# A change to a kernel

A Trainium2 kernel in raw Bass. Each change is traced through the code before it is run; then its result is given, and at the end why.

## The inputs

From the reference program:

~~~python
D_MODEL = 1024
BATCH = 1
SEQ = 256
DEPTH = 1
DEC_BATCH = 8
DEC_SEQ = 4
PAST_LEN = 2048
PAGE_SIZE = 128
POOL_WINDOWS = (2, 4, 8, 16)
POOL_GROUPS = 4
POOL_GROUP_DIM = D_MODEL // 8
D_POOL = POOL_GROUPS * POOL_GROUP_DIM
POOL_BUF = 16 - 1
RET_HEADS = 4
RET_DK = D_MODEL // 8
RET_DV = D_MODEL // 4
D_RET_K = RET_HEADS * RET_DK
D_RET_V = RET_HEADS * RET_DV
RET_CHUNK = 128
ROPE_BASE = 10000.0
IN_WIDTHS = (D_POOL, D_RET_K, D_RET_K, D_RET_V, D_RET_V, D_MODEL, D_MODEL)
D_IN = D_POOL + 2 * D_RET_K + 2 * D_RET_V + 2 * D_MODEL
N_EXPERTS = 64
TOP_K = 8
N_GROUPS = 8
TOPK_GROUPS = 4
D_EXPERT = D_MODEL // 4
ROUTED_SCALE = 2.5
N_MOD = 6
EPS = 1e-6
kernel_name = "hybrid_pool_retention_moe_decode_step"
_drawn_inputs = setup_inputs
def setup_inputs(seed: int = 0) -> dict:
    key = jax.random.key(seed)
    ks = jax.random.split(key, 32)
    nrm = jax.random.normal
    f32 = jnp.float32
    inp = {
        "x_prompt": nrm(ks[0], (BATCH, SEQ, D_MODEL), f32),
        "x_sample": nrm(ks[1], (DEC_BATCH, DEC_SEQ, D_MODEL), f32),
        "c_prompt": nrm(ks[2], (BATCH, D_MODEL), f32),
        "c_sample": nrm(ks[3], (DEC_BATCH, D_MODEL), f32),
        "state_pool": nrm(ks[4], (DEPTH, DEC_BATCH, POOL_BUF, D_POOL), f32),
        "state_ret": 0.5 * nrm(ks[5], (DEPTH, DEC_BATCH, RET_HEADS, RET_DK, RET_DV), f32),
        "w_ada": 0.5 * D_MODEL ** -0.5 * nrm(ks[6], (DEPTH, D_MODEL, N_MOD * D_MODEL), f32),
        "b_ada": 0.01 * nrm(ks[7], (DEPTH, N_MOD * D_MODEL), f32),
        "g_norm1": 1.0 + 0.01 * nrm(ks[8], (DEPTH, D_MODEL), f32),
        "w_in": D_MODEL ** -0.5 * nrm(ks[9], (DEPTH, D_MODEL, D_IN), f32),
        "w_pool_group": POOL_GROUP_DIM ** -0.5 * nrm(ks[10], (DEPTH, POOL_GROUPS, POOL_GROUP_DIM, POOL_GROUP_DIM), f32),
        "pool_scale": 1.0 + 0.1 * nrm(ks[11], (DEPTH, D_POOL), f32),
        "w_branch_pool": D_POOL ** -0.5 * nrm(ks[12], (DEPTH, D_POOL, D_MODEL), f32),
        "w_branch_ret": D_RET_V ** -0.5 * nrm(ks[13], (DEPTH, D_RET_V, D_MODEL), f32),
        "w_out": D_MODEL ** -0.5 * nrm(ks[14], (DEPTH, D_MODEL, D_MODEL), f32),
        "g_norm2": 1.0 + 0.01 * nrm(ks[15], (DEPTH, D_MODEL), f32),
        "w_router": D_MODEL ** -0.5 * nrm(ks[16], (DEPTH, D_MODEL, N_EXPERTS), f32),
        "b_router": 0.01 * nrm(ks[17], (DEPTH, N_EXPERTS), f32),
        "w_exp_gate": D_MODEL ** -0.5 * nrm(ks[18], (DEPTH, N_EXPERTS, D_MODEL, D_EXPERT), f32),
        "w_exp_up": D_MODEL ** -0.5 * nrm(ks[19], (DEPTH, N_EXPERTS, D_MODEL, D_EXPERT), f32),
        "w_exp_down": D_EXPERT ** -0.5 * nrm(ks[20], (DEPTH, N_EXPERTS, D_EXPERT, D_MODEL), f32),
        "w_sh_gate": D_MODEL ** -0.5 * nrm(ks[21], (DEPTH, D_MODEL, D_EXPERT), f32),
        "w_sh_up": D_MODEL ** -0.5 * nrm(ks[22], (DEPTH, D_MODEL, D_EXPERT), f32),
        "w_sh_down": D_EXPERT ** -0.5 * nrm(ks[23], (DEPTH, D_EXPERT, D_MODEL), f32),
        "g_final": 1.0 + 0.01 * nrm(ks[24], (D_MODEL,), f32),
    }
    return inp
def setup_inputs(seed=0):
    import zlib
    import numpy as np
    out = dict(_drawn_inputs(seed))
    spreads = {}
    factors = {}
    for name, (base, spread) in spreads.items():
        noise = np.random.default_rng([zlib.crc32(name.encode()), seed]).standard_normal(out[name].shape)
        drawn = base * np.exp(spread * noise) if base else spread * noise
        out[name] = __import__('jax').numpy.asarray(drawn.astype(out[name].dtype))
    for name, factor in factors.items():
        out[name] = (out[name] * factor).astype(out[name].dtype)
    return out
~~~

## The kernel

This version passes the check below. Parts that the changes do not touch are left out, as marked.

~~~python
from contextlib import ExitStack
import numpy as np
import concourse.bass as bass
from concourse import mybir
ALU = mybir.AluOpType
ACT = mybir.ActivationFunctionType
F32 = mybir.dt.float32
F32R = mybir.dt.float32r
I32 = mybir.dt.int32
AX_X = mybir.AxisListType.X
P = 128
D = 1024
KD = D // P
SEQ, DEC_B, DEC_L = 256, 8, 4
NS = DEC_B * DEC_L
T = SEQ + NS
TOK = [(0, P), (P, P), (SEQ, NS)]
PAST = 2048
WINDOWS = (2, 4, 8, 16)
PB = 15
G = 4
DV = 256
CHUNK = 128
NMOD = 6
NSEQ = 1 + DEC_B
CQ = 32
AC = 4 * 512
E = 64
NG, EG = 8, 8
DE = 256
SCALE_OUT = 2.5
EPS = 1e-6
BC = 512
RING = 3
LOW = -1e30
C_ID, C_SWAP, C_ONES = 0, P, 2 * P
C_COS = 3 * P
C_SIN = C_COS + T
C_INTRA = C_SIN + T
C_QDEC = C_INTRA + G * P
C_INTRAS = C_QDEC + G * (CHUNK + NS)
C_ICNT = C_INTRAS + G * NS
C_KDEC = C_ICNT + G * 16
C_KDECS = C_KDEC + G
C_ROWB = C_KDECS + G
C_UP = C_ROWB + DEC_B
C_SLOT = C_UP + P
C_ENUM = C_SLOT + P
C_OVER = C_ENUM + 1
C_FULL = C_OVER + 40
C_QUAD = C_FULL + 4
C_TIE = C_QUAD + 9
C_TIECOL = C_TIE + E
C_RANK = C_TIECOL + 1
C_CAP = C_RANK + E
NC_COLS = C_TIE
NC_ALL = C_CAP + E
C = 64
KEY0 = 1000.0
FIXED = 4
N_LH = 7
HEAVY = N_LH + 1
LIGHT = 4 * N_LH
MID = E - FIXED - HEAVY - LIGHT
F_LH = FIXED
F_H = F_LH + 5 * N_LH
F_M = F_H + 1
UNIT = {"light": (4, 32), "mid": (2, 64), "heavy": (1, 128)}
MAX_OVER = 36
NCH = E + 40
MIN_Q, MAX_Q = MID // 4, (MID + MAX_OVER) // 4
Z_U, Z_Q, Z_K, Z_G, Z_A, Z_B = 0, 4, 8, 12, 20, 28
NZ = 36
V_ADA, V_G1, V_G2, V_GF, V_PS = 0, 48, 56, 64, 72
NV = 76
def entry_ranks():
    r = np.zeros(E)
    r[0:FIXED] = np.arange(FIXED)
    heavy, mid, light = FIXED, FIXED + HEAVY, FIXED + HEAVY + MID
    for t in range(N_LH):
        r[F_LH + 5 * t:F_LH + 5 * t + 4] = light + 4 * t + np.arange(4)
        r[F_LH + 5 * t + 4] = heavy + t
    r[F_H] = heavy + N_LH
    r[F_M:E] = mid + np.arange(MID)
    return r
def entry_caps(r):
    cap = np.full(E, 64.0)
    cap[(r >= FIXED) & (r < FIXED + HEAVY)] = 128.0
    cap[r >= E - LIGHT] = 32.0
    return cap
def log_decays():
    f = np.float32
    return np.log(f(1.0) - np.power(f(2.0), f(-5.0) - np.arange(G, dtype=f))).astype(f)
def shape_constants():
# ... lines 95 to 100 left out
    pos = np.concatenate([np.arange(SEQ), np.tile(PAST + np.arange(DEC_L), DEC_B)]).astype(f)
# ... lines 102 to 132 left out
def bcast(ap, at, n):
    wide = ap.unsqueeze(at)
    shape = list(wide.shape)
    shape[at] = n
    return wide.broadcast_to(shape)
def build(nc, consts, x_prompt, x_sample, c_prompt, c_sample, state_pool, state_ret, w_ada, b_ada, g_norm1,
# ... lines 139 to 144 left out
    with ExitStack() as ctx:
        def sb(name, shape):
            return ctx.enter_context(nc.sbuf_tensor(name, shape, F32))
        def sb_r(name, shape):
            return ctx.enter_context(nc.sbuf_tensor(name, shape, F32R))
        def sem(name):
            return ctx.enter_context(nc.semaphore(name))
        xT = sb("xT", [P, KD, T])
        hT = sb("hT", [P, KD, T])
        cst = sb("cst", [P, NC_COLS])
# ... lines 155 to 163 left out
        def mb(name, shape):
            return mixer.enter_context(nc.sbuf_tensor(name, shape, F32))
        ring = mb("ring", [P, RING, KD * BC])
        split = ExitStack()
        t_hi, t_lo = ([split.enter_context(nc.sbuf_tensor(f"t_{name}{j}", [P, KD, P], F32R)) for j in range(4)]
                      for name in ("hi", "lo"))
        x_hi = split.enter_context(nc.sbuf_tensor("x_hi", [P, KD, T], F32R))
        x_lo = split.enter_context(nc.sbuf_tensor("x_lo", [P, KD, T], F32R))
        split.close()
        S = mb("S", [P, G, DEC_B, DV])
        scratch = mb("scratch", [P, 5100])
        v = mb("v", [P, 3, D])
        zT = mb("zT", [P, NZ, T])
# ... lines 177 to 193 left out
        sh_gu = shared.enter_context(nc.sbuf_tensor("sh_gu", [P, 2, KD, DE], F32))
        sh_dn = shared.enter_context(nc.sbuf_tensor("sh_dn", [P, 2, D], F32))
# ... lines 196 to 213 left out
        ids = ctx.enter_context(nc.sbuf_tensor("ids", [1, NCH], I32))
        nquads = ctx.enter_context(nc.sbuf_tensor("nquads", [1, 2], I32))
        routing = ExitStack()
        def rb(name, shape):
            return routing.enter_context(nc.sbuf_tensor(name, shape, F32))
# ... lines 219 to 233 left out
        ident = cst[:, C_ID:C_ID + P]
# ... lines 235 to 239 left out
        vrow = scratch[:, 3072:3072 + P]
        crow = scratch[0:NSEQ, 3200:3200 + D]
        prow = sT[:, :, :].rearrange("p u t -> p (u t)")[0:DEC_B * PB, 0:G * P]
        LP, LS = SEQ + PB, DEC_L + PB
        PW = G * LP + G * DEC_B * LS
# ... lines 245 to 252 left out
        bank = [ctx.enter_context(nc.psum_tensor(f"bank{i}", [P, 512], F32)) for i in range(8)]
# ... lines 254 to 256 left out
            def __init__(self):
                self.n = 0
            def take(self, k=1):
                a = self.n
                self.n += k
                return a if k == 1 else range(a, a + k)
        def bk(ringno, n):
            return ringno * 4 + n % 4
        def fill_wait(pe, r, n, more=0):
            if isinstance(more, int) and n + 4 * more < 4:
                return
            pe.wait_ge(free[bk(r, n)], n // 4 + more)
        def read_wait(eng, r, n, more=0):
            eng.wait_ge(ready[bk(r, n)], n // 4 + 1 + more)
        def drain_wait(eng, r, n, more=0):
            eng.wait_ge(free[bk(r, n)], n // 4 + 1 + more)
        Z, Y = Tiles(), Tiles()
        z_x = Z.take(KD)
        z_vec = Z.take()
        z_n1 = Z.take()
        z_ara = [Z.take()]
        y_moda = [Y.take()]
        z_vt = Z.take(8)
        z_uqk = Z.take(12)
        z_swap = Z.take(8)
        z_v = Z.take(6)
        z_pool = Z.take()
# ... lines 284 to 305 left out
        Z_END, Y_END = Z.n, Y.n
# ... lines 307 to 309 left out
            def __init__(self):
                self.n = 0
                self.count = [0] * 8
            def on(self, b):
                self.count[b] += 1
                return b, self.count[b] - 1
            def take(self, k=1):
                got = [self.on((self.n + j) % 8) for j in range(k)]
                self.n += k
                return got[0] if k == 1 else got
        M = Fills()
# ... lines 321 to 335 left out
        B_GU, B_T, B_C = 0, 1, 2
        B_RING = (3, 4, 5, 6, 7)
# ... lines 338 to 357 left out
            def ring(self, k):
                got = [M.on(B_RING[(Turn.spin + j) % 5]) for j in range(k)]
                Turn.spin += k
                return got
            def entry_of(self, s):
                return self.entry + sum(UNIT[k][0] for k in self.kinds[:s])
            def follow(self, last):
                self.a_before, self.c_before = last.a, [last.c[-1], *self.c]
        def turn_before(f):
            return f[0], f[1] - per[f[0]]
        LH, MM = ("light", "heavy"), ("mid", "mid")
# ... lines 369 to 384 left out
        before = list(M.count)
# ... lines 386 to 395 left out
        def at(q, step, base):
            return base if q is None else q * step + base
        def slots_of(kind, s):
            return {"light": (0, 1, 2, 3), "mid": (2 * s, 2 * s + 1), "heavy": (4,)}[kind]
        def loads_of(turn, kind, q):
            if kind == "heavy":
                return at(q, 1, turn.nth_heavy + 1)
            return at(q, 1, turn.n + 1 - (turn.n > t_heavy.n))
        def later(f, q):
            return f[1] if q is None else q * per[f[0]] + f[1]
        def m_fill_wait(pe, f, q=None):
            if f[1] > 0:
                pe.wait_ge(mfree[f[0]], later(f, q))
        def m_read_wait(eng, f, q=None):
            eng.wait_ge(mready[f[0]], later((f[0], f[1] + 1), q))
        def m_drain_wait(eng, f, q=None):
            eng.wait_ge(mfree[f[0]], later((f[0], f[1] + 1), q))
        ld = {k: sem(f"loaded_{k}") for k in ("consts", "x", "small", "pool", "state", "wpg", "router", "tables")}
        ring_in = [sem(f"ring_in{i}") for i in range(RING)]
        stored = sem("stored")
        S_ = {}
        for name in ("eps", "ada_used", "xT_sq", "h1", "rot", "qd_s", "pm", "kbl", "osq", "sig_ab", "silu_g",
                     "gated", "merged", "x1_sq", "h2", "router_set", "x2_sq", "yT", "gates_s", "yh_s", "sg_s", "xh_s", "y_staged",
                     "tile_hi", "tile_lo", "x_hi", "x_lo",
# ... lines 420 to 422 left out
        N_ADA_A, N_UQK, N_V, N_FM, N_ADA_B = 4, 3, 2, 6, 8
# ... lines 424 to 435 left out
        N_TILES = 4 * (N_V + N_UQK + N_FM)
        TILES_PER_TURN = 4 * RING
        def raw_tile(t):
            return wblk(N_ADA_A + t // 4)[:, :, t % 4 * P:(t % 4 + 1) * P]
        last_fill.update({n_br + j: (0, z_r[4 * j + 3]) for j in range(2)})
        last_fill.update({n_wo + j: (0, z_m[4 * j + 3]) for j in range(2)})
        def slot(n):
            return n % RING
        def wblk(n):
            return ring[:, slot(n), :].rearrange("p (k c) -> p k c", k=KD)
        def arrived(pe, n, more=0):
            pe.wait_ge(ring_in[slot(n)], 16 * (n // RING + 1) + more)
        def slabs(n):
            return ring[:, slot(n), :].rearrange("p (k c) -> p k c", k=2)
        def ada_slabs(g, j):
            return wada.rearrange("(k p) c -> p k c", p=P)[:, 2 * j:2 * j + 2, bass.ds(AC * g, AC)]
        def cols(w, c0):
            return w.rearrange("(k p) c -> p k c", p=P)[:, :, bass.ds(c0, BC)]
# ... lines 454 to 457 left out
        def strided(ap):
            return ap.rearrange("p (q k) -> p k q", k=KD)
        def grouped(ap, c):
            return ap.rearrange("p (k q) -> p k q", k=KD)[:, :, 64 * c:64 * c + 64]
        rat = [0]
        def part(n):
            rat[0] += n
            return rwork[:, rat[0] - n:rat[0]]
        def by_token(n):
            return part(3 * n).rearrange("p (t e) -> p t e", t=3)
# ... lines 468 to 477 left out
        def table(at_, n):
            return ctab[:, at_ - C_TIE:at_ - C_TIE + n]
        N_FRONT_STORES = 1 + 2 + 1 + G
        block = ctx.enter_context(nc.Block())
        def load_turns(eng, less=0):
            eng.wait_ge(S_["chunks_s"], 2)
            return eng.value_load(nquads[0:1, less:less + 1], min_val=MIN_Q - less, max_val=MAX_Q - less)
        @block.sync
        def _(sp):
            sp.dma_start(xin[:, 0:2, :], x_prompt[0].rearrange("(t p) d -> p t d", p=P)).then_inc(ld["x"], 16)
            sp.dma_start(xin[0:NS, 2, :], x_sample.rearrange("b l d -> (b l) d")).then_inc(ld["x"], 16)
            sp.dma_start(cst[:, :], consts[:, 0:NC_COLS]).then_inc(ld["consts"], 16)
            sp.dma_start(crow[0:1, :], c_prompt).then_inc(ld["small"], 16)
            sp.dma_start(crow[1:NSEQ, :], c_sample).then_inc(ld["small"], 16)
            for row, src, n in ((V_ADA, b_ada, 48), (V_G1, g_norm1, 8), (V_G2, g_norm2, 8), (V_PS, pool_scale, 4)):
                sp.dma_start(vrow[row:row + n, :], src[0].rearrange("(r c) -> r c", c=P)).then_inc(ld["small"], 16)
            sp.dma_start(vrow[V_GF:V_GF + 8, :], g_final.rearrange("(r c) -> r c", c=P)).then_inc(ld["small"], 16)
            def used(n):
                if n in last_fill:
                    read_wait(sp, *last_fill[n])
                if n in ada_count:
                    sp.wait_ge(S_["ada_used"], ada_count[n])
                if N_ADA_A <= n <= n_adab:
                    sp.wait_ge(S_["tile_lo"], 4 * (n - N_ADA_A + 1))
            def stream(n, src):
                if n >= RING:
                    used(n - RING)
                sp.dma_start(slabs(n) if n < N_ADA_A or n_adab <= n < n_bp else wblk(n), src)\
                  .then_inc(ring_in[slot(n)], 16)
            def load_gate_up(dst, wg, wu, arrive):
                sp.dma_start(dst[:, 0, :, :], wg).then_inc(arrive, 16)
                sp.dma_start(dst[:, 1, :, :], wu).then_inc(arrive, 16)
            def routed(e):
                return (w_exp_gate[0, bass.ds(e, 1)].rearrange("a (p k) f -> p (a k) f", p=P),
                        w_exp_up[0, bass.ds(e, 1)].rearrange("a (p k) f -> p (a k) f", p=P),
                        w_exp_down[0, bass.ds(e, 1)].rearrange("a (p f) d -> p (a f) d", p=P))
            for j in range(N_ADA_A):
                stream(j, ada_slabs(0, j))
            sp.dma_start(prow, state_pool[0].rearrange("b r c -> (b r) c")).then_inc(ld["pool"], 16)
            for j in range(N_V):
                stream(n_v + j, cols(win, BC * (N_UQK + j)))
            for j in range(N_UQK):
                stream(n_uqk + j, cols(win, BC * j))
            sp.dma_start(wpg[:, :, :], w_pool_group[0].rearrange("g c d -> c g d")).then_inc(ld["wpg"], 16)
            sp.dma_start(wrt[:, :, :], w_router[0].rearrange("(k p) e -> p k e", p=P)).then_inc(ld["router"], 16)
            sp.dma_start(brow[:, :], bcast(b_router[0], 0, P)).then_inc(ld["router"], 16)
            for j in range(N_FM):
                stream(n_fm + j, cols(win, BC * (N_UQK + N_V + j)))
            sp.dma_start(new_pool_sample[0, :, 0:PB - DEC_L, :], state_pool[0, :, DEC_L:PB, :]).then_inc(stored, 16)
            for j in range(N_ADA_B):
                if j == RING:
                    read_wait(sp, 0, z_fm[-1])
                    sp.wait_ge(S_["tile_lo"], N_TILES + 4)
                    for h in range(G):
                        sp.dma_start(S[:, h, :, :], state_ret[0, :, h].rearrange("b d e -> d b e"))\
                          .then_inc(ld["state"], 16)
                stream(n_adab + j, ada_slabs(1 + j // 4, j % 4))
            used(n_bp - RING)
            sp.dma_start(ring[:, slot(n_bp), :].rearrange("p (k c) -> p k c", k=G),
                         w_branch_pool[0].rearrange("(k p) c -> p k c", p=P)).then_inc(ring_in[slot(n_bp)], 16)
            for n in z_tail:
                drain_wait(sp, 0, n)
            sp.dma_start(new_pool_prompt[0, 0], ptail[0:PB, 0, :]).then_inc(stored, 16)
            sp.dma_start(new_pool_sample[0, :, PB - DEC_L:PB, :],
# ... lines 542 to 549 left out
            for j in range(2):
                stream(n_wo + j, cols(w_out[0], BC * j))
            drain_wait(sp, 1, y_s1[G - 1])
            sp.dma_start(new_ret_prompt[0, 0].rearrange("h d e -> d h e"), SP0[:, :, :]).then_inc(stored, 16)
            for h in range(G):
                for n in y_ss[h]:
                    drain_wait(sp, 1, n)
                sp.dma_start(new_ret_sample[0, :, h].rearrange("b d e -> d b e"), S[:, h, :, :]).then_inc(stored, 16)
            sp.wait_ge(stored, 16 * N_FRONT_STORES)
            sp.dma_start(ctab[:, :], consts[0:E, C_TIE:NC_ALL]).then_inc(ld["tables"], 16)
            load_gate_up(w_gu[0], *routed(0)[0:2], gu_in[0])
            for j in range(2):
# ... lines 562 to 568 left out
            def expert(entry):
                return routed(sp.value_load(ids[0:1, bass.ds(entry, 1)], min_val=0, max_val=E - 1))
            def load_down(j, wd):
                sp.dma_start(w_dn[j][:, :, :], wd).then_inc(dn_in[j], 16)
# ... lines 573 to 631 left out
        def _(pe):
            def done(ins, r, n):
                ins.then_inc(ready[bk(r, n)], 1)
            def out(r, n):
                return bank[bk(r, n)]
            def sums(r, n, rows, arrive=None):
                fill_wait(pe, r, n)
                for k, row in enumerate(rows):
                    if arrive is not None:
                        pe.wait_ge(arrive, k + 1)
                    last = pe.matmul(out(r, n)[:, 0:T], ones, row, start=(k == 0), stop=(k == len(rows) - 1))
                done(last, r, n)
            def ada(n0, z, y):
                def turn(g):
                    fill_wait(pe, 1, y[g])
                    drain_wait(pe, 0, z[g])
                    for f in range(4):
                        last = pe.transpose(out(1, y[g])[:, f * P:(f + 1) * P], arow[:, g, f * P:(f + 1) * P], ident)
                    done(last, 1, y[g])
                for g in range(len(z)):
                    fill_wait(pe, 0, z[g])
                    for j in range(4):
                        n = n0 + 4 * g + j
                        arrived(pe, n)
                        for kk in range(2):
                            k = 2 * j + kk
                            for c in range(4):
                                last = pe.matmul(out(0, z[g])[c * CQ:(c + 1) * CQ, :], cT[:, k, :],
                                                 slabs(n)[:, kk, c * BC:(c + 1) * BC], start=(k == 0), stop=(k == KD - 1))
                        if j < 3:
                            last.then_inc(S_["ada_used"], 1)
                    done(last, 0, z[g])
                    if g > 0:
                        turn(g - 1)
                turn(len(z) - 1)
            def feature_major(z0, w, srcT, kt=KD, nf=4, more=0):
                for f in range(nf):
                    fill_wait(pe, 0, z0 + f, more)
                    for k in range(kt):
                        last = pe.matmul(out(0, z0 + f)[:, 0:T], w[:, k, f * P:(f + 1) * P], srcT[:, k, :],
                                         start=(k == 0), stop=(k == kt - 1))
                    done(last, 0, z0 + f)
            pe.wait_ge(ld["consts"], 16)
            pe.wait_ge(ld["x"], 32)
            for k in range(KD):
                n = z_x[k]
                fill_wait(pe, 0, n)
                for t, (t0, w) in enumerate(TOK):
                    last = pe.transpose(out(0, n)[:, t0:t0 + w], xin[0:w, t, k * P:(k + 1) * P], ident[0:w, 0:w])
                done(last, 0, n)
            pe.wait_ge(ld["small"], 16 * 7)
            fill_wait(pe, 0, z_vec)
            pe.transpose(out(0, z_vec)[:, 0:NV], vrow[0:NV, :], ident[0:NV, 0:NV])
            for k in range(KD):
                last = pe.transpose(out(0, z_vec)[:, P + k * NSEQ:P + (k + 1) * NSEQ],
                                    crow[:, k * P:(k + 1) * P], ident[0:NSEQ, 0:NSEQ])
            done(last, 0, z_vec)
            sums(0, z_n1, [zT[:, k, :] for k in range(KD)], S_["xT_sq"])
            drain_wait(pe, 0, z_vec)
            ada(0, z_ara, y_moda)
            def projected(z, t, more=0):
                fill_wait(pe, 0, z, more)
                pe.wait_ge(S_["tile_lo"], t + 1 + more * 4)
                for k in range(KD):
                    if t == 0:
                        pe.wait_ge(S_["x_lo"], k + 1)
                    pe.matmul(out(0, z)[:, 0:T], t_hi[t % 4][:, k, :], x_hi[:, k, :], start=(k == 0), stop=False)
                    pe.matmul(out(0, z)[:, 0:T], t_hi[t % 4][:, k, :], x_lo[:, k, :], start=False, stop=False)
                    last = pe.matmul(out(0, z)[:, 0:T], t_lo[t % 4][:, k, :], x_hi[:, k, :], start=False,
                                     stop=(k == KD - 1))
                done(last, 0, z)
            for j, z in enumerate([*z_vt, *z_uqk]):
                projected(z, j)
            for j in range(8):
                fill_wait(pe, 0, z_swap[j])
                drain_wait(pe, 0, z_uqk[4 + j])
                done(pe.matmul(out(0, z_swap[j])[:, 0:T], swap, zT[:, Z_Q + j, :], start=True, stop=True), 0, z_swap[j])
            for j in range(N_V):
                for t, (t0, w) in enumerate(TOK):
                    n = z_v[3 * j + t]
                    fill_wait(pe, 0, n)
                    for f in range(4):
                        last = pe.transpose(out(0, n)[0:w, f * P:(f + 1) * P], zT[:, Z_G + 4 * j + f, t0:t0 + w],
                                            ident)
                    done(last, 0, n)
            pe.wait_ge(ld["pool"], 16)
            fill_wait(pe, 0, z_pool)
            for g in range(G):
                last = pe.transpose(out(0, z_pool)[:, g * 120:(g + 1) * 120], prow[:, g * P:(g + 1) * P],
                                    ident[0:120, 0:120])
            done(last, 0, z_pool)
            for t, (t0, w) in enumerate([(SEQ - PB, PB), (SEQ, NS)]):
                fill_wait(pe, 0, z_tail[t])
                for g in range(G):
                    last = pe.transpose(out(0, z_tail[t])[0:w, g * P:(g + 1) * P], zT[:, Z_U + g, t0:t0 + w], ident)
                done(last, 0, z_tail[t])
            pe.wait_ge(S_["rot"], 8)
            for t, (t0, w) in enumerate(TOK):
                fill_wait(pe, 0, z_kt[t])
                for h in range(G):
                    last = pe.transpose(out(0, z_kt[t])[0:w, h * P:(h + 1) * P], zT[:, Z_K + h, t0:t0 + w], ident)
# ... lines 733 to 736 left out
            ada(n_adab, z_arb, y_modb)
            pe.wait_ge(ld["wpg"], 16)
            for g in range(G):
                fill_wait(pe, 0, z_pg[g])
                pe.wait_ge(S_["pm"], g + 1)
                done(pe.matmul(out(0, z_pg[g])[:, 0:T], wpg[:, g, :], zT[:, Z_U + g, :], start=True, stop=True),
                     0, z_pg[g])
            for n in z_v:
                drain_wait(pe, 0, n)
            for n in z_kt:
                drain_wait(pe, 0, n)
            def scores(h):
                n = y_sc[h]
                fill_wait(pe, 1, n)
                for t, (t0, w) in enumerate(TOK):
                    last = pe.matmul(out(1, n)[0:w, t0:t0 + w], zT[:, Z_K + h, t0:t0 + w], zT[:, Z_Q + h, t0:t0 + w],
                                     start=True, stop=True)
                done(last, 1, n)
            def state_step(n, h, c):
                fill_wait(pe, 1, n)
                done(pe.matmul(out(1, n)[:, 0:DV], ktok[:, c, h * P:(h + 1) * P], v[:, c, h * DV:(h + 1) * DV],
                               start=True, stop=True), 1, n)
            def head_sums(h):
                pe.wait_ge(S_["osq"], h + 1)
                sums(1, y_hn[h], [hT[:, 4 + 2 * (h % 2) + et, :] for et in range(2)])
            for h in range(G + 1):
# ... lines 763 to 765 left out
                if h == 0:
                    pe.wait_ge(ld["state"], 16 * G)
                    pe.wait_ge(S_["qd_s"], G)
                    pe.wait_ge(S_["kbl"], 1)
                    continue
                g = h - 1
                drain_wait(pe, 1, y_sc[g])
                drain_wait(pe, 1, y_s0[g])
                for et in range(2):
                    n = z_o[g][et]
                    e0 = g * DV + et * P
                    o = out(0, n)
                    fill_wait(pe, 0, n)
                    pe.matmul(o[:, 0:P], v[:, 0, e0:e0 + P], sT[:, g % 2, 0:P], start=True, stop=True)
                    pe.matmul(o[:, P:SEQ], v[:, 1, e0:e0 + P], sT[:, g % 2, P:SEQ], start=True, stop=False)
# ... lines 781 to 790 left out
                for bp in range(DEC_B // 2):
                    n = y_ss[g][bp]
                    fill_wait(pe, 1, n)
                    for u in range(2):
                        last = pe.matmul(out(1, n)[:, u * DV:(u + 1) * DV], kblk[:, 2 * bp + u, g * P:(g + 1) * P],
# ... lines 796 to 818 left out
            def filled(ins, n):
                ins.then_inc(mready[n[0]], 1)
            def mout(n):
                return bank[n[0]]
# ... lines 823 to 831 left out
            def shared_gate_up(i):
                m, f = divmod(i, 2)
                m_fill_wait(pe, m_sgu[i])
                for k in range(KD):
                    last = pe.matmul(mout(m_sgu[i])[:, 0:T], sh_gu[:, m, k, f * P:(f + 1) * P],
                                     hT[:, k, :], start=(k == 0), stop=(k == KD - 1))
                filled(last, m_sgu[i])
# ... lines 839 to 895 left out
            def gather(n, c, width, q=None):
                m_fill_wait(pe, n, q)
                for k in range(2):
                    f0 = (2 * c + k) * P
                    o = mout(n)[:, k * width:(k + 1) * width]
                    for t in range(2):
                        pe.matmul(o, xh[:, t, f0:f0 + P], oh[:, t, 0:width], start=(t == 0), stop=False)
                        pe.matmul(o, xl[:, t, f0:f0 + P], oh[:, t, 0:width], start=False, stop=False)
                    last = pe.matmul(o, xs[:, f0:f0 + P], oh[:, 2, 0:width], start=False, stop=True)
                filled(last, n)
            def scatter(fills, ks, buf, q):
                for k in ks:
                    m_fill_wait(pe, fills[k], q)
                    pe.matmul(mout(fills[k])[:, 0:T], yh[:, k * P:(k + 1) * P], pt[buf][:, :], start=True, stop=False)
                    filled(pe.matmul(mout(fills[k])[:, 0:T], yl[:, k * P:(k + 1) * P], pt[buf][:, :],
                                     start=False, stop=True), fills[k])
# ... lines 912 to 984 left out
                for t, (t0, w) in enumerate(TOK):
                    n = m_y[3 * c + t]
                    m_fill_wait(pe, n, turns)
                    for k in range(4):
                        last = pe.transpose(mout(n)[0:w, k * P:(k + 1) * P], hT[:, 4 * c + k, t0:t0 + w], ident)
                    filled(last, n)
        @block.gpsimd
        def _(pool):
            with pool.Fori(0, (N_TILES + 4) // TILES_PER_TURN) as i:
                for t in range(TILES_PER_TURN):
                    pool.wait_ge(S_["tile_hi"], i * TILES_PER_TURN + (t + 1))
                    pool.tensor_tensor(t_lo[t % 4][:, :, :], raw_tile(t), t_hi[t % 4][:, :, :].bitcast(F32), ALU.subtract)\
                        .then_inc(S_["tile_lo"], 1)
        @block.scalar
        def _(act):
            def copy(dst, src, **kw):
                return act.activation(dst, src, ACT.Copy, **kw)
            def src(r, n):
                return bank[bk(r, n)]
            def freed(ins, r, n):
                ins.then_inc(free[bk(r, n)], 1)
            def root(r, n, mean_of, dst):
                read_wait(act, r, n)
                act.wait_ge(S_["eps"], 1)
                freed(act.activation(dst, src(r, n)[:, 0:T], ACT.Sqrt, scale=1.0 / mean_of, bias=eps_col[:, 0:1]), r, n)
            def ada_rows(z):
                for g, n in enumerate(z):
                    read_wait(act, 0, n)
                    freed(copy(arow[:, g, :], src(0, n)[:, :]), 0, n)
            for k in range(KD):
                read_wait(act, 0, z_x[k])
                freed(copy(xT[:, k, :], src(0, z_x[k])[:, 0:T]), 0, z_x[k])
            root(0, z_n1, D, rstd[:, :])
            ada_rows(z_ara)
            def tile_high(t, turn=0):
                if t % 4 == 0:
                    arrived(act, N_ADA_A + t // 4, turn * 16)
                copy(t_hi[t % 4][:, :, :], raw_tile(t)).then_inc(S_["tile_hi"], 1)
            for t in range(4):
                tile_high(t)
            for k in range(KD):
                act.wait_ge(S_["h1"], k + 1)
                copy(x_hi[:, k, :], hT[:, k, :]).then_inc(S_["x_hi"], 1)
            for t, n in enumerate([*z_vt, *z_uqk]):
                read_wait(act, 0, n)
                freed(copy(zT[:, Z_G + t if t < 8 else Z_U + t - 8, :], src(0, n)[:, 0:T]), 0, n)
                tile_high(t + 4)
            for j in range(N_V):
                for t, (t0, w) in enumerate(TOK):
                    n = z_v[3 * j + t]
# ... lines 1035 to 1049 left out
            for n in z_fm[-4:]:
                drain_wait(act, 0, n)
            act.activation(zT[:, Z_A:Z_A + 16, :], zT[:, Z_A:Z_A + 16, :], ACT.Sigmoid).then_inc(S_["sig_ab"], 1)
            act.activation(zT[:, Z_G:Z_G + 8, :], zT[:, Z_G:Z_G + 8, :], ACT.Silu).then_inc(S_["silu_g"], 1)
# ... lines 1054 to 1057 left out
            for h in range(G):
# ... lines 1059 to 1064 left out
                for et in range(2):
                    drain_wait(act, 0, z_o[h][et])
                    last = act.activation(hT[:, 4 + 2 * (h % 2) + et, :], zT[:, (Z_Q, Z_K)[et] + h, :], ACT.Square)
                last.then_inc(S_["osq"], 1)
# ... lines 1069 to 1072 left out
            def msrc(n):
                return bank[n[0]]
            def mfreed(ins, n):
                ins.then_inc(mfree[n[0]], 1)
# ... lines 1077 to 1092 left out
            def slots_in(n, c, width, q=None):
                m_read_wait(act, n, q)
                mfreed(copy(xsel[:, 2 * c:2 * c + 2, 0:width],
                            msrc(n)[:, 0:2 * width].rearrange("p (k s) -> p k s", k=2)), n)
# ... lines 1097 to 1129 left out
        def _(dve):
            chain = [0]
            def link(ins):
                chain[0] += 1
                ins.then_inc(dve_chain, 1)
                dve.wait_ge(dve_chain, chain[0])
            def src(r, n):
                return bank[bk(r, n)]
            def freed(ins, r, n):
                ins.then_inc(free[bk(r, n)], 1)
            def toks(ap):
                return ap.rearrange("p k (b l) -> p k b l", b=DEC_B)
            def normed(sums_at):
                drain_wait(dve, *sums_at)
                link(dve.reciprocal(rstd[:, :], rstd[:, :]))
                link(dve.tensor_tensor(hT[:, :, :], xT[:, :, :], bcast(rstd[:, :], 1, KD), ALU.mult))
            def modulation_scale(gs, g_at, scale):
                link(dve.scalar_tensor_tensor(gs[:, :, :], modT[:, scale:scale + KD, :], 1.0,
                                              bcast(vecT[:, g_at:g_at + KD], 2, NSEQ), ALU.add, ALU.mult))
            def modulate(gs, shift, modulated):
                hs = toks(hT[:, :, SEQ:T])
                link(dve.tensor_tensor(hs, hs, bcast(gs[:, :, 1:NSEQ], 3, DEC_L), ALU.mult))
                dve.tensor_tensor(hs, hs, bcast(modT[:, shift:shift + KD, 1:NSEQ], 3, DEC_L), ALU.add)
                for k in range(KD):
                    dve.tensor_scalar(hT[:, k, 0:SEQ], hT[:, k, 0:SEQ], gs[:, k, 0:1], modT[:, shift + k, 0:1],
                                      ALU.mult, ALU.add).then_inc(modulated, 1)
            def mod_rows(y, g):
                read_wait(dve, 1, y)
                by_block = lambda ap: ap.rearrange("p (c f) s -> p c f s", c=4)
                rows = slice(16 * g, 16 * g + 16)
                freed(dve.tensor_tensor(by_block(modT[:, rows, :]),
                                        src(1, y)[:, :].rearrange("p (f c s) -> p c f s", f=4, c=4)[:, :, :, 0:NSEQ],
                                        by_block(bcast(vecT[:, V_ADA + 16 * g:V_ADA + 16 * g + 16], 2, NSEQ)),
                                        ALU.add), 1, y)
            dve.memset(eps_col[:, :], EPS).then_inc(S_["eps"], 1)
            dve.memset(cT[:, :, NSEQ:CQ], 0.0)
            for k in range(KD):
                drain_wait(dve, 0, z_x[k])
                dve.tensor_tensor(zT[:, k, :], xT[:, k, :], xT[:, k, :], ALU.mult).then_inc(S_["xT_sq"], 1)
            read_wait(dve, 0, z_vec)
            link(dve.tensor_copy(vecT[:, :], src(0, z_vec)[:, 0:NV]))
            freed(dve.tensor_copy(cT[:, :, 0:NSEQ], src(0, z_vec)[:, P:P + KD * NSEQ].rearrange("p (k s) -> p k s", s=NSEQ)),
                  0, z_vec)
            normed((0, z_n1))
            mod_rows(y_moda[0], 0)
            drain_wait(dve, 1, y_moda[0])
            modulation_scale(gs1, V_G1, KD)
            modulate(gs1, 0, S_["h1"])
            for k in range(KD):
                dve.wait_ge(S_["x_hi"], k + 1)
                dve.tensor_tensor(x_lo[:, k, :], hT[:, k, :], x_hi[:, k, :].bitcast(F32), ALU.subtract)\
                   .then_inc(S_["x_lo"], 1)
            rt = qd[:, :, :].rearrange("p h c -> p (h c)")
            for j in range(8):
                q = zT[:, Z_Q + j, :]
                read_wait(dve, 0, z_swap[j])
                dve.tensor_tensor(rt[:, 0:T], q, cst[:, C_COS:C_COS + T], ALU.mult)
                freed(dve.tensor_tensor(rt[:, T:2 * T], src(0, z_swap[j])[:, 0:T], cst[:, C_SIN:C_SIN + T], ALU.mult),
                      0, z_swap[j])
                drain_wait(dve, 0, z_swap[j])
                dve.tensor_tensor(q, rt[:, 0:T], rt[:, T:2 * T], ALU.add).then_inc(S_["rot"], 1)
                dve.wait_ge(S_["rot"], j + 1)
# ... lines 1192 to 1195 left out
            for t, (t0, w) in enumerate(TOK):
                read_wait(dve, 0, z_kt[t])
                dst, dec = (ktok[:, t, :], C_KDEC) if t < 2 else (ktoks, C_KDECS)
                last = dve.tensor_tensor(dst.rearrange("p (h d) -> p h d", h=G),
                                         src(0, z_kt[t])[0:w, :].rearrange("p (h d) -> p h d", h=G),
                                         bcast(cst[0:w, dec:dec + G], 2, P), ALU.mult)
                freed(last, 0, z_kt[t])
            drain_wait(dve, 0, z_kt[2])
            read_wait(dve, 0, z_fm[-1])
            link(dve.memset(extp[:, :, 0:PB], 0.0))
            dve.tensor_copy(extp[:, :, PB:LP], zT[:, Z_U:Z_U + G, 0:SEQ])
            for g in range(G):
                if g == 0:
                    drain_wait(dve, 0, z_pool)
                dve.tensor_copy(exts[:, g, :, 0:PB], stT[:, g, :].rearrange("p (b r) -> p b r", b=DEC_B))
                last = dve.tensor_copy(exts[:, g, :, PB:LS], zT[:, Z_U + g, SEQ:T].rearrange("p (b l) -> p b l", b=DEC_B))
# ... lines 1212 to 1246 left out
            for g in range(2):
                drain_wait(dve, 1, y_modb[g])
            def masked(h):
                n = y_sc[h]
                read_wait(dve, 1, n)
                dve.tensor_tensor(sT[:, h % 2, 0:SEQ].rearrange("p (c q) -> p c q", c=2),
                                  src(1, n)[:, 0:SEQ].rearrange("p (c q) -> p c q", c=2),
                                  bcast(cst[:, C_INTRA + h * P:C_INTRA + (h + 1) * P], 1, 2), ALU.mult)
                freed(dve.tensor_tensor(sT[0:NS, h % 2, SEQ:T], src(1, n)[0:NS, SEQ:T],
                                        cst[0:NS, C_INTRAS + h * NS:C_INTRAS + (h + 1) * NS], ALU.mult), 1, n)
                read_wait(dve, 1, y_s0[h])
                freed(dve.tensor_copy(SP0[:, h, :], src(1, y_s0[h])[:, 0:DV]), 1, y_s0[h])
            def under_gate(h):
                dve.wait_ge(S_["silu_g"], 1)
                drain_wait(dve, 1, y_hn[h])
                u = zT[:, Z_U + h, :]
                link(dve.reciprocal(u, u))
                gg = zT[:, Z_G + 2 * h:Z_G + 2 * h + 2, :]
                link(dve.tensor_tensor(gg, gg, bcast(u, 1, 2), ALU.mult))
                for et in range(2):
                    o = zT[:, (Z_Q, Z_K)[et] + h, :]
                    g_ = zT[:, Z_G + 2 * h + et, :]
                    last = dve.tensor_tensor(g_, g_, o, ALU.mult)
                last.then_inc(S_["gated"], 1)
            for h in range(G + 1):
                if h < G:
                    masked(h)
                if h > 0:
                    g = h - 1
                    read_wait(dve, 1, y_s1[g])
                    drain_wait(dve, 1, y_s0[g])
                    freed(dve.scalar_tensor_tensor(SP0[:, g, :], SP0[:, g, :], s_dec[g], src(1, y_s1[g])[:, 0:DV],
                                                   ALU.mult, ALU.add), 1, y_s1[g])
# ... lines 1280 to 1294 left out
            for j in range(KD):
                read_wait(dve, 0, z_r[j])
                b = zT[:, Z_B + j, :]
                freed(dve.tensor_tensor(b, b, src(0, z_r[j])[:, 0:T], ALU.mult), 0, z_r[j])
                drain_wait(dve, 0, z_r[j])
                drain_wait(dve, 0, z_a[j])
                dve.tensor_tensor(zT[:, Z_A + j, :], zT[:, Z_A + j, :], b, ALU.add).then_inc(S_["merged"], 1)
            def residual(z, k, gate, last_sem):
                read_wait(dve, 0, z)
                m = src(0, z)
                tmp = zT[:, 8 + k, SEQ:T]
                dve.scalar_tensor_tensor(xT[:, k, 0:SEQ], m[:, 0:SEQ], modT[:, gate + k, 0:1], xT[:, k, 0:SEQ],
                                         ALU.mult, ALU.add)
                freed(dve.tensor_tensor(tmp.rearrange("p (b l) -> p b l", b=DEC_B),
                                        m[:, SEQ:T].rearrange("p (b l) -> p b l", b=DEC_B),
                                        bcast(modT[:, gate + k, 1:NSEQ], 2, DEC_L), ALU.mult), 0, z)
                drain_wait(dve, 0, z)
                link(dve.tensor_tensor(xT[:, k, SEQ:T], xT[:, k, SEQ:T], tmp, ALU.add))
                dve.tensor_tensor(zT[:, k, :], xT[:, k, :], xT[:, k, :], ALU.mult).then_inc(last_sem, 1)
# ... lines 1314 to 1357 left out
            def msrc(n):
                return bank[n[0]]
            def mfreed(ins, n):
                ins.then_inc(mfree[n[0]], 1)
            def shared_rows(f):
                m_drain_wait(dve, m_sgu[f])
                m_read_wait(dve, m_sgu[2 + f])
                mfreed(dve.tensor_tensor(hidS[:, f, :], sgS[:, f, :], msrc(m_sgu[2 + f])[:, 0:T], ALU.mult), m_sgu[2 + f])
# ... lines 1366 to 1447 left out
            def gated_one_hot(kind, entry, s, built):
                dve.wait_ge(S_["oh_s"], built)
                ne, ns = UNIT[kind]
                ones_ = oh[:, :, s * P:(s + 1) * P].bitcast(F32)
                dve.tensor_tensor(ohg[:, :, :].rearrange("p t (j s) -> p t j s", j=ne),
                                  ones_.rearrange("p t (j s) -> p t j s", j=ne),
                                  bcast(gatec[:, :, bass.ds(entry, ne)], 3, ns), ALU.mult).then_inc(S_["ohg_s"], 1)
            def add_up(fills, ks, q):
                for k in ks:
                    m_read_wait(dve, fills[k], q)
                    mfreed(dve.tensor_tensor(acc[:, k, :], acc[:, k, :], msrc(fills[k])[:, 0:T], ALU.add), fills[k])
# ... lines 1459 to 1514 left out
_INS = ["x_prompt", "x_sample", "c_prompt", "c_sample", "state_pool", "state_ret", "w_ada", "b_ada", "g_norm1",
        "w_in", "w_pool_group", "pool_scale", "w_branch_pool", "w_branch_ret", "w_out", "g_norm2", "w_router",
        "b_router", "w_exp_gate", "w_exp_up", "w_exp_down", "w_sh_gate", "w_sh_up", "w_sh_down", "g_final"]
_OUTS = [(1, SEQ, D), (DEC_B, DEC_L, D), (1, 1, PB, 512), (1, 1, G, P, DV), (1, DEC_B, PB, 512), (1, DEC_B, G, P, DV)]
def kernel(**inputs):
# ... lines 1520 to 1523 left out
    args = [nc.dram_tensor("consts", arrays["consts"].shape, F32, kind="ExternalInput").ap()]
    for name in _INS:
        arrays[f"in_{name}"] = np.ascontiguousarray(inputs[name])
        args.append(nc.dram_tensor(f"in_{name}", arrays[f"in_{name}"].shape, F32, kind="ExternalInput").ap())
    for i, shape in enumerate(_OUTS):
        args.append(nc.dram_tensor(f"out_{i}", shape, F32, kind="ExternalOutput").ap())
# ... lines 1530 to 1533 left out
~~~

## The check

Each version is built for the chip and then run in the instruction-level simulator with its race detector on. The run must end, and the outputs must be finite and agree with the reference within bounds. A version can fail by a data race, a semaphore race, a deadlock, NaN or inf, wrong values, a read of memory that it has not written, or a refusal by the build. The simulator fills memory that was never written with NaN and refuses most reads of bytes that still belong to an earlier tile. The race detector takes semaphore waits and drains, with what follows from them, as order. Queue order serves between TensorE's matmuls and transposes, except in the row-tile case below; on another engine it does not order a compute instruction's write after an earlier compute instruction's read, whatever the distance. It also counts as data races, when nothing orders them, two engines on one PSUM bank and 32-partition quadrant, reads included; two matmuls from different row tiles of one tiling mode into one bank and quadrant; and two Pool instructions in which different Q7 cores both read or both write the same 16 partitions, the cores being counted from each operand's start partition. A wait on an engine's compute instruction covers its earlier compute instructions. Most reads of SBUF or PSUM bytes last written under another tensor's name are refused, padding included.

## Change 1, to the kernel above

~~~diff
--- before.py
+++ after.py
@@ -271,10 +271,10 @@
         def drain_wait(eng, r, n, more=0):
             eng.wait_ge(free[bk(r, n)], n // 4 + 1 + more)
         Z, Y = Tiles(), Tiles()
+        z_vec = Z.take()
         z_x = Z.take(KD)
-        z_vec = Z.take()
+        z_ara = [Z.take()]
         z_n1 = Z.take()
-        z_ara = [Z.take()]
         y_moda = [Y.take()]
         z_vt = Z.take(8)
         z_uqk = Z.take(12)
@@ -484,11 +484,11 @@
             return eng.value_load(nquads[0:1, less:less + 1], min_val=MIN_Q - less, max_val=MAX_Q - less)
         @block.sync
         def _(sp):
+            sp.dma_start(cst[:, 0:C_COS], consts[:, 0:C_COS]).then_inc(ld["consts"], 16)
+            sp.dma_start(crow[0:1, :], c_prompt).then_inc(ld["small"], 16)
+            sp.dma_start(crow[1:NSEQ, :], c_sample).then_inc(ld["small"], 16)
             sp.dma_start(xin[:, 0:2, :], x_prompt[0].rearrange("(t p) d -> p t d", p=P)).then_inc(ld["x"], 16)
             sp.dma_start(xin[0:NS, 2, :], x_sample.rearrange("b l d -> (b l) d")).then_inc(ld["x"], 16)
-            sp.dma_start(cst[:, :], consts[:, 0:NC_COLS]).then_inc(ld["consts"], 16)
-            sp.dma_start(crow[0:1, :], c_prompt).then_inc(ld["small"], 16)
-            sp.dma_start(crow[1:NSEQ, :], c_sample).then_inc(ld["small"], 16)
             for row, src, n in ((V_ADA, b_ada, 48), (V_G1, g_norm1, 8), (V_G2, g_norm2, 8), (V_PS, pool_scale, 4)):
                 sp.dma_start(vrow[row:row + n, :], src[0].rearrange("(r c) -> r c", c=P)).then_inc(ld["small"], 16)
             sp.dma_start(vrow[V_GF:V_GF + 8, :], g_final.rearrange("(r c) -> r c", c=P)).then_inc(ld["small"], 16)
@@ -513,6 +513,7 @@
                         w_exp_down[0, bass.ds(e, 1)].rearrange("a (p f) d -> p (a f) d", p=P))
             for j in range(N_ADA_A):
                 stream(j, ada_slabs(0, j))
+            sp.dma_start(cst[:, C_COS:NC_COLS], consts[:, C_COS:NC_COLS]).then_inc(ld["consts"], 16)
             sp.dma_start(prow, state_pool[0].rearrange("b r c -> (b r) c")).then_inc(ld["pool"], 16)
             for j in range(N_V):
                 stream(n_v + j, cols(win, BC * (N_UQK + j)))
@@ -641,7 +642,7 @@
                         pe.wait_ge(arrive, k + 1)
                     last = pe.matmul(out(r, n)[:, 0:T], ones, row, start=(k == 0), stop=(k == len(rows) - 1))
                 done(last, r, n)
-            def ada(n0, z, y):
+            def ada(n0, z, y, between=None):
                 def turn(g):
                     fill_wait(pe, 1, y[g])
                     drain_wait(pe, 0, z[g])
@@ -660,6 +661,8 @@
                                                  slabs(n)[:, kk, c * BC:(c + 1) * BC], start=(k == 0), stop=(k == KD - 1))
                         if j < 3:
                             last.then_inc(S_["ada_used"], 1)
+                        if j == 1 and between is not None:
+                            between()
                     done(last, 0, z[g])
                     if g > 0:
                         turn(g - 1)
@@ -672,6 +675,13 @@
                                          start=(k == 0), stop=(k == kt - 1))
                     done(last, 0, z0 + f)
             pe.wait_ge(ld["consts"], 16)
+            pe.wait_ge(ld["small"], 16 * 7)
+            fill_wait(pe, 0, z_vec)
+            pe.transpose(out(0, z_vec)[:, 0:NV], vrow[0:NV, :], ident[0:NV, 0:NV])
+            for k in range(KD):
+                last = pe.transpose(out(0, z_vec)[:, P + k * NSEQ:P + (k + 1) * NSEQ],
+                                    crow[:, k * P:(k + 1) * P], ident[0:NSEQ, 0:NSEQ])
+            done(last, 0, z_vec)
             pe.wait_ge(ld["x"], 32)
             for k in range(KD):
                 n = z_x[k]
@@ -679,16 +689,8 @@
                 for t, (t0, w) in enumerate(TOK):
                     last = pe.transpose(out(0, n)[:, t0:t0 + w], xin[0:w, t, k * P:(k + 1) * P], ident[0:w, 0:w])
                 done(last, 0, n)
-            pe.wait_ge(ld["small"], 16 * 7)
-            fill_wait(pe, 0, z_vec)
-            pe.transpose(out(0, z_vec)[:, 0:NV], vrow[0:NV, :], ident[0:NV, 0:NV])
-            for k in range(KD):
-                last = pe.transpose(out(0, z_vec)[:, P + k * NSEQ:P + (k + 1) * NSEQ],
-                                    crow[:, k * P:(k + 1) * P], ident[0:NSEQ, 0:NSEQ])
-            done(last, 0, z_vec)
-            sums(0, z_n1, [zT[:, k, :] for k in range(KD)], S_["xT_sq"])
             drain_wait(pe, 0, z_vec)
-            ada(0, z_ara, y_moda)
+            ada(0, z_ara, y_moda, lambda: sums(0, z_n1, [zT[:, k, :] for k in range(KD)], S_["xT_sq"]))
             def projected(z, t, more=0):
                 fill_wait(pe, 0, z, more)
                 pe.wait_ge(S_["tile_lo"], t + 1 + more * 4)
@@ -988,13 +990,6 @@
                     for k in range(4):
                         last = pe.transpose(mout(n)[0:w, k * P:(k + 1) * P], hT[:, 4 * c + k, t0:t0 + w], ident)
                     filled(last, n)
-        @block.gpsimd
-        def _(pool):
-            with pool.Fori(0, (N_TILES + 4) // TILES_PER_TURN) as i:
-                for t in range(TILES_PER_TURN):
-                    pool.wait_ge(S_["tile_hi"], i * TILES_PER_TURN + (t + 1))
-                    pool.tensor_tensor(t_lo[t % 4][:, :, :], raw_tile(t), t_hi[t % 4][:, :, :].bitcast(F32), ALU.subtract)\
-                        .then_inc(S_["tile_lo"], 1)
         @block.scalar
         def _(act):
             def copy(dst, src, **kw):
@@ -1020,11 +1015,12 @@
                 if t % 4 == 0:
                     arrived(act, N_ADA_A + t // 4, turn * 16)
                 copy(t_hi[t % 4][:, :, :], raw_tile(t)).then_inc(S_["tile_hi"], 1)
-            for t in range(4):
-                tile_high(t)
+            tile_high(0)
             for k in range(KD):
                 act.wait_ge(S_["h1"], k + 1)
                 copy(x_hi[:, k, :], hT[:, k, :]).then_inc(S_["x_hi"], 1)
+            for t in range(1, 4):
+                tile_high(t)
             for t, n in enumerate([*z_vt, *z_uqk]):
                 read_wait(act, 0, n)
                 freed(copy(zT[:, Z_G + t if t < 8 else Z_U + t - 8, :], src(0, n)[:, 0:T]), 0, n)
@@ -1175,10 +1171,18 @@
             drain_wait(dve, 1, y_moda[0])
             modulation_scale(gs1, V_G1, KD)
             modulate(gs1, 0, S_["h1"])
+            def tile_low(t, turn=0):
+                dve.wait_ge(S_["tile_hi"], turn * TILES_PER_TURN + (t + 1))
+                dve.tensor_tensor(t_lo[t % 4][:, :, :], raw_tile(t), t_hi[t % 4][:, :, :].bitcast(F32), ALU.subtract)\
+                   .then_inc(S_["tile_lo"], 1)
+            tile_low(0)
             for k in range(KD):
                 dve.wait_ge(S_["x_hi"], k + 1)
                 dve.tensor_tensor(x_lo[:, k, :], hT[:, k, :], x_hi[:, k, :].bitcast(F32), ALU.subtract)\
                    .then_inc(S_["x_lo"], 1)
+            for t in range(1, 24):
+                tile_low(t)
+            dve.wait_ge(ld["consts"], 32)
             rt = qd[:, :, :].rearrange("p h c -> p (h c)")
             for j in range(8):
                 q = zT[:, Z_Q + j, :]
@@ -1201,6 +1205,9 @@
                                          bcast(cst[0:w, dec:dec + G], 2, P), ALU.mult)
                 freed(last, 0, z_kt[t])
             drain_wait(dve, 0, z_kt[2])
+            with dve.Fori(0, N_FM // RING) as i:
+                for j in range(TILES_PER_TURN):
+                    tile_low(24 + j, i)
             read_wait(dve, 0, z_fm[-1])
             link(dve.memset(extp[:, :, 0:PB], 0.0))
             dve.tensor_copy(extp[:, :, PB:LP], zT[:, Z_U:Z_U + G, 0:SEQ])
~~~

### Trace

1. The diff, hunk by hunk.
 - Tile numbers on ring 0: `z_vec` is taken before `z_x`, and `z_ara` before `z_n1`.
 - SP: the `cst` load is split. Columns 0 to C_COS come first and `crow` precedes `xin`. Columns C_COS to NC_COLS come after the four ada blocks, on the same `ld["consts"]`.
 - PE: `ada` gets a `between` callback after j == 1. The `z_vec` transposes move ahead of the `z_x` loop, and `sums(z_n1)` moves into the callback.
 - The gpsimd block that wrote `t_lo` goes.
 - ACT: only `tile_high(0)` precedes the `x_hi` copies; tiles 1 to 3 follow them.
 - DVE: `tile_low` for tiles 0, 1 to 23, and a `Fori` of two turns of 12; a wait on `ld["consts"]` for 32.

2. New tile numbers. `z_vec` = 0, `z_x` = 1..8, `z_ara[0]` = 9, `z_n1` = 10, and `z_vt` still starts at 11. With `return ringno * 4 + n % 4`, `z_vec` is bank 0, `z_x[0..2]` are banks 1, 2, 3, `z_x[3]` (n = 4) is bank 0, `z_x[7]` (n = 8) is bank 0, `z_ara` is bank 1 and `z_n1` is bank 2. Before, `z_x` was 0..7 and `z_vec` was 8, also bank 0 but as its third fill.

3. The split constants load. PE waits `pe.wait_ge(ld["consts"], 16)` while two DMAs now add 16 each. Can the second one's increments meet the first wait? The second is issued after `stream(3, ...)`, where n >= RING calls `used(0)`. The table `ada_count` lies in left-out lines; if it holds block 0, that waits on `ada_used`, which PE increments only in `ada`, after its consts wait. The early readers need `ident` and `ones`, columns 0..383, all inside the first piece; C_COS is 384. DVE waits for 32 before reading cos and sin. This hunk shows no fault in printed lines.

4. The callback in `ada`. The group in bank 1 is open across j = 0..3, and `sums` writes bank 2 between. The Trainium skill says the start flag clears bits over the output's own 2 KiB bank and written quadrants, so bank 1's partial sum survives. Python's `last` in `sums` is a local of `sums`, so `done(last, 0, z[g])` still names the j = 3 matmul. The second call, `ada(n_adab, ...)`, passes no callback. ACT takes `root(0, z_n1, ...)` before `ada_rows`, and `z_n1` is finished midway through `ada`, so that order does not close a cycle.

5. The moved `z_vec` transposes on PE. Its waits are consts 16 and small 16 * 7: two `crow` loads, four in the row loop, one for V_GF, so seven. `fill_wait(pe, 0, 0)` returns at once since 0 < 4. The transposes write bank 0, columns 0..75 and 128..199, and `done` makes ready[0] = 1.

6. Next on PE, the `z_x` loop. For k = 0, 1, 2, n = 1, 2, 3: no fill wait, banks 1 to 3 filled, ready 1 each. For k = 3, n = 4: `if ... n + 4 * more < 4` is false, so `pe.wait_ge(free[bk(r, n)], n // 4 + more)` is free[0] >= 1. Which instruction gives that first increment? The only earlier tile in bank 0 is `z_vec`, so it must be its reader.

7. The reader of `z_vec` is DVE: `read_wait(dve, 0, z_vec)`, a `tensor_copy` into `vecT`, then `freed(dve.tensor_copy(cT...), 0, z_vec)`. The lines ahead of it on DVE, which the diff leaves as they were, are two memsets and `for k in range(KD): drain_wait(dve, 0, z_x[k])` with a squaring per k. These lines are printed without a gap. The diff's line offsets there (1020 to 1015, then 1175 to 1171, with one net added line in the former hunk) show no unseen edit between.

8. DVE by hand. k = 0: free[1] >= 1, given by ACT's copy of n = 1. k = 1 and 2: free[2] and free[3] >= 1, likewise. k = 3: `drain_wait` for n = 4 is free[0] >= 4 // 4 + 1 = 2. DVE therefore needs both the `z_vec` release and the drain of n = 4 before it goes on. The `z_vec` release is its own later instruction.

9. ACT by hand. Its first work is `read_wait(act, 0, z_x[k])`. For k = 0..2 it passes and frees banks 1 to 3. For k = 3 it waits ready[0] >= 2. That second increment is PE's `done` for n = 4, which PE has not reached. Could ACT increment free[0] otherwise? Its only releases are through `freed` on tiles it has read, and ACT stands before any other in its program.

10. The cycle: PE at n = 4 waits free[0] >= 1; that comes only from DVE's copy of `z_vec`; DVE stands at k = 3 waiting free[0] >= 2, which needs ACT's release of n = 4; ACT waits for PE's fill of n = 4. SP never touches `free`, and gpsimd has no program now. No schedule changes this, since each engine's waits stand in its own stream. In the old numbering `z_vec` was n = 8, filled after all `z_x` tiles, so DVE's order fitted.

11. Remaining places, briefly. `tile_low` on DVE has both SBUF inputs starting at partition 0 and an F32R destination, the form `x_lo` already has. Rewriting `t_lo[t % 4]` needs PE done with tile t - 4: ACT's `read_wait` of that tile precedes `tile_high(t)`, whose `tile_hi` increment `tile_low(t)` awaits. Counts: N_TILES is 44, plus 4 makes 48, and 24 + 2 * 12 = 48. With four `tile_high` up front and one per projection over 20 tiles, tiles up to 23 exist before the DVE swap stage, so that wait is met. ACT's later tile loop is partly left out.

12. Does anything go wrong earlier than the stop? Before it PE writes banks 0 to 3, ACT reads 1 to 3 after `ready`, and DVE squares the three `xT` rows after `free`. No bank is shared without a wait, and no read of unwritten bytes appears in the printed lines. The removed block leaves `tile_lo` with a new producer. The finding is the cycle of step 10, certain on every schedule and met within the first tiles, ahead of anything the later hunks could bring. The forecast is a deadlock: the run is expected never to get past the fourth `z_x` transpose group.

Verdict before the run: it deadlocks (chance of passing: 2 in 100).

### Result

The version deadlocked.

~~~text
DeadlockException: Deadlock detected!
simulate(): machine quiescent with 49 timeline(s) still parked — deadlock:
  core 0 I-3471: parked on SemWait { wait: SyncWait { sync_type: semaphore, id: 100, ant_name: Some("ready0"), wait_mode: sem_ge_imm, wait_value: Some(2), wait_reg: None }, receive_overhead_ns: 8 }
  core 0 I-4066: parked on SemWait { wait: SyncWait { sync_type: semaphore, id: 108, ant_name: Some("free0"), wait_mode: sem_ge_imm, wait_value: Some(2), wait_reg: None }, receive_overhead_ns: 7 }
[cut]
~~~

## Trying a fix

Step 10 of the trace found this cycle. The `ready0` wait for 2 is ACT's for tile 4, and the `free0` wait for 2 is DVE's for tile 4. PE's wait for `free0` at 1 lies in the cut part. DVE must release `z_vec` before its `z_x` loop.

~~~diff
--- before.py
+++ after.py
@@ -1160,11 +1160,11 @@
             dve.memset(eps_col[:, :], EPS).then_inc(S_["eps"], 1)
             dve.memset(cT[:, :, NSEQ:CQ], 0.0)
-            for k in range(KD):
-                drain_wait(dve, 0, z_x[k])
-                dve.tensor_tensor(zT[:, k, :], xT[:, k, :], xT[:, k, :], ALU.mult).then_inc(S_["xT_sq"], 1)
             read_wait(dve, 0, z_vec)
             link(dve.tensor_copy(vecT[:, :], src(0, z_vec)[:, 0:NV]))
             freed(dve.tensor_copy(cT[:, :, 0:NSEQ], src(0, z_vec)[:, P:P + KD * NSEQ].rearrange("p (k s) -> p k s", s=NSEQ)),
                   0, z_vec)
+            for k in range(KD):
+                drain_wait(dve, 0, z_x[k])
+                dve.tensor_tensor(zT[:, k, :], xT[:, k, :], xT[:, k, :], ALU.mult).then_inc(S_["xT_sq"], 1)
             normed((0, z_n1))
             mod_rows(y_moda[0], 0)
~~~

DVE now gives `free[0]` its first increment after `ready[0]` reaches 1, so PE can fill tile 4, ACT can drain it, and DVE's wait for 2 is met. Every semaphore total stays the same, and the squares still come before `normed`. The remaining risk is a hidden fault in the split constants load or the tile loops, which rest partly on left-out lines; the printed counts agree. Chance of passing: 85 in 100.

The patched version passed the check.

The run confirms that releasing `z_vec` before the squaring loop ends the deadlock and that the whole change then passes; the patched version was not run on a chip. The patch cures the fault: it adds no wait and gives up no part of the change, since PE now fills `z_vec` ahead of every `z_x` tile. No other printed place needs mending. The split constants load and the tile loops were not tested alone. The release of `z_vec` need not come before the whole `z_x` loop, as the try's introduction says: it has to come before DVE's wait for tile 4, at k = 3.

## Why change 1 failed

Each engine's waits stand in its own stream, and the fill and drain counts of a bank follow tile order; both come from the code. So an engine must not wait for a later tile of a bank before it has given its own release of an earlier one. DVE's order broke this rule because the change made `z_vec` the first tile of bank 0.

A chip would hang too: the Trainium skill's page on debugging hangs lists an unsatisfiable set of semaphore waits as a cause.

The trace in hindsight. The forecast before change 1 ran was right. Steps 6 to 10 decided it. One clause is false as worded: step 10 says SP never touches `free`, but SP waits on it through `drain_wait(sp, 0, n)`; in the printed lines it never increments it, so the cycle stands. The recounts hold: seven `small` loads, C_COS = 384, `z_vt` from 11, N_TILES = 44, and 24 + 2 * 12 = 48. Step 3 rested in part on the left-out `ada_count`, and step 11 on a partly left-out ACT loop. The patched version, which alters only DVE's order, passed with the split constants load, the callback in `ada` and the move of `t_lo` to DVE in place, so the check accepts them together. No second fault showed.

To carry over. When tiles that share a ring of banks are renumbered, check that the releases of each bank's tiles fit the new order: replay each engine's fill, read and drain waits through every reuse of a bank whose order changed, including consumers the diff leaves alone.
